# Retiming the schedule of the w_out block-sum steps inside the second half of the input-projection job loop

A Trainium2 kernel in Tile, reviewed for correctness before it was run.

## The reference

~~~python
import math
import jax, jax.numpy as jnp
from jax import lax
import numpy as np
D_MODEL = 1024
BATCH = 1
SEQ = 2048
DEPTH = 1
D_MIX = D_MODEL
GLA_WIDTH = D_MIX // 2
GLA_HEADS = 4
GLA_DK = GLA_WIDTH // 2 // GLA_HEADS
GLA_DV = GLA_WIDTH // GLA_HEADS
GLA_RANK = 16
GLA_TAU = 16.0
GLA_CHUNK = 64
DSA_WIDTH = D_MIX - GLA_WIDTH
DSA_HEADS = 8
DSA_DH = DSA_WIDTH // DSA_HEADS
DSA_PATTERN = ((128, 1), (512, 4), (2048, 16))
DSA_BLOCK = 128
REL_BUCKETS = 32
REL_MAX_DIST = 2048
D_FF = 4 * D_MODEL
EPS = 1e-6
NEG = -1e30
IN_SPLITS = (
    GLA_HEADS * GLA_DK,
    GLA_HEADS * GLA_DK,
    GLA_WIDTH,
    GLA_WIDTH,
    GLA_RANK,
    DSA_WIDTH,
    DSA_WIDTH,
    DSA_WIDTH,
)
D_IN = sum(IN_SPLITS)
kernel_name = "hymba_gla_dilated_swa_block"
def rmsnorm(x, g):
    xf = x.astype(jnp.float32)
    y = xf * lax.rsqrt(jnp.mean(xf * xf, axis=-1, keepdims=True) + EPS)
    return (y * g.astype(jnp.float32)).astype(x.dtype)
def t5_bucket(dist):
    max_exact = REL_BUCKETS // 2
    n = np.maximum(dist, 0)
    large = max_exact + (np.log(np.maximum(n, 1) / max_exact)
                         / math.log(REL_MAX_DIST / max_exact)
                         * (REL_BUCKETS - max_exact)).astype(np.int32)
    large = np.minimum(large, REL_BUCKETS - 1)
    return np.where(n < max_exact, n, large).astype(np.int32)
def gla_mixer(q, k, v, glog):
    B, S, H, dk = q.shape
    dv = v.shape[-1]
    C = GLA_CHUNK
    n = S // C
    f32 = jnp.float32
    q = (q.astype(f32) * dk ** -0.5).reshape(B, n, C, H, dk)
    k = k.astype(f32).reshape(B, n, C, H, dk)
    v = v.astype(f32).reshape(B, n, C, H, dv)
    b = jnp.cumsum(glog.astype(f32).reshape(B, n, C, H, dk), axis=2)
    b_last = b[:, :, -1]
    q_dec = q * jnp.exp(b)
    k_inv = k * jnp.exp(-b)
    k_end = k * jnp.exp(b_last[:, :, None] - b)
    causal = jnp.tril(jnp.ones((C, C), dtype=bool))
    att = jnp.einsum('bnihk,bnjhk->bnhij', q_dec, k_inv)
    att = jnp.where(causal, att, 0.0)
    o_intra = jnp.einsum('bnhij,bnjhv->bnihv', att, v)
    inc = jnp.einsum('bnjhk,bnjhv->bnhkv', k_end, v)
    def step(state, inp):
        decay, upd = inp
        return decay[..., None] * state + upd, state
    _, s_prev = lax.scan(step, jnp.zeros((B, H, dk, dv), f32),
                         (jnp.exp(b_last).swapaxes(0, 1), inc.swapaxes(0, 1)))
    s_prev = s_prev.swapaxes(0, 1)
    o_inter = jnp.einsum('bnihk,bnhkv->bnihv', q_dec, s_prev)
    return (o_intra + o_inter).reshape(B, S, H, dv)
def dilated_branch(q, k, v, rel_bias, window, dilation):
    B, S, H, Dh = q.shape
    L = DSA_BLOCK
    span = window // dilation
    unit = dilation * L
    Sp = -(-S // unit) * unit
    n = Sp // dilation
    nb = n // L
    f32 = jnp.float32
    def to_sub(t):
        t = jnp.pad(t, ((0, 0), (0, Sp - S), (0, 0), (0, 0)))
        return t.reshape(B, n, dilation, H, Dh).transpose(0, 2, 3, 1, 4)
    def band(t):
        tb = jnp.pad(t, ((0, 0), (0, 0), (0, 0), (L, 0), (0, 0))).reshape(B, dilation, H, nb + 1, L, Dh)
        return jnp.concatenate([tb[:, :, :, :-1], tb[:, :, :, 1:]], axis=4)
    qb = to_sub(q).reshape(B, dilation, H, nb, L, Dh)
    kb = band(to_sub(k))
    vb = band(to_sub(v))
    steps = L + np.arange(L)[:, None] - np.arange(2 * L)[None, :]
    in_band = (steps >= 0) & (steps <= span)
    key_idx = np.arange(nb)[:, None, None] * L + np.arange(2 * L)[None, None, :] - L
    mask = jnp.asarray(in_band[None] & (key_idx >= 0))
    bias = jnp.transpose(rel_bias[t5_bucket(steps * dilation)], (2, 0, 1)).astype(f32)
    s = jnp.einsum('bdhcqe,bdhcke->bdhcqk', qb, kb).astype(f32) + bias[:, None]
    s = jnp.where(mask, s, NEG)
    m = jnp.max(s, axis=-1, keepdims=True)
    p = jnp.exp(s - m)
    den = jnp.sum(p, axis=-1, keepdims=True)
    o = jnp.einsum('bdhcqk,bdhcke->bdhcqe', p, vb.astype(f32)) / den
    lse = (m + jnp.log(den))[..., 0]
    o = o.reshape(B, dilation, H, n, Dh).transpose(0, 3, 1, 2, 4).reshape(B, Sp, H, Dh)[:, :S]
    lse = lse.reshape(B, dilation, H, n).transpose(0, 3, 1, 2).reshape(B, Sp, H)[:, :S]
    return o, lse
def dilated_mixer(q, k, v, rel_bias):
    q = q * DSA_DH ** -0.5
    outs, lses = [], []
    for window, dilation in DSA_PATTERN:
        o, lse = dilated_branch(q, k, v, rel_bias, window, dilation)
        outs.append(o)
        lses.append(lse)
    w = jax.nn.softmax(jnp.stack(lses, axis=0), axis=0)
    return jnp.sum(w[..., None] * jnp.stack(outs, axis=0), axis=0)
def setup_inputs(seed: int = 0) -> dict:
    key = jax.random.key(seed)
    ks = jax.random.split(key, 16)
    f32 = jnp.float32
    nrm = lambda k, shape, scale: jax.random.normal(k, shape, f32) * scale
    return {
        "x": jax.random.normal(ks[0], (BATCH, SEQ, D_MODEL), f32),
        "attn_norm_g": 1.0 + nrm(ks[1], (DEPTH, D_MODEL), 0.02),
        "w_in": nrm(ks[2], (DEPTH, D_MODEL, D_IN), D_MODEL ** -0.5),
        "gla_gate_w2": nrm(ks[3], (DEPTH, GLA_RANK, GLA_HEADS * GLA_DK), GLA_RANK ** -0.5),
        "gla_gate_b": nrm(ks[4], (DEPTH, GLA_HEADS * GLA_DK), 0.1),
        "gla_norm_g": 1.0 + nrm(ks[5], (DEPTH, GLA_WIDTH), 0.02),
        "rel_bias": nrm(ks[6], (REL_BUCKETS, DSA_HEADS), 0.1),
        "w_out": nrm(ks[7], (DEPTH, D_MIX, D_MODEL), D_MIX ** -0.5),
        "mlp_norm_g": 1.0 + nrm(ks[8], (DEPTH, D_MODEL), 0.02),
        "w_ff1": nrm(ks[9], (DEPTH, D_MODEL, D_FF), D_MODEL ** -0.5),
        "w_ff2": nrm(ks[10], (DEPTH, D_FF, D_MODEL), D_FF ** -0.5),
        "final_norm_g": 1.0 + nrm(ks[11], (D_MODEL,), 0.02),
    }
def reference(x, attn_norm_g, w_in, gla_gate_w2, gla_gate_b, gla_norm_g, rel_bias,
              w_out, mlp_norm_g, w_ff1, w_ff2, final_norm_g):
    B, S, _ = x.shape
    split_at = [int(i) for i in np.cumsum(IN_SPLITS)[:-1]]
    h = x
    for l in range(DEPTH):
        nx = rmsnorm(h, attn_norm_g[l])
        proj = jnp.einsum('bsd,dp->bsp', nx, w_in[l])
        gq, gk, gv, gr, glow, dq, dk_, dv_ = jnp.split(proj, split_at, axis=-1)
        gate_pre = (jnp.einsum('bsr,rk->bsk', glow, gla_gate_w2[l]) + gla_gate_b[l]).astype(jnp.float32)
        glog = jax.nn.log_sigmoid(gate_pre) / GLA_TAU
        o_a = gla_mixer(gq.reshape(B, S, GLA_HEADS, GLA_DK),
                        gk.reshape(B, S, GLA_HEADS, GLA_DK),
                        gv.reshape(B, S, GLA_HEADS, GLA_DV),
                        glog.reshape(B, S, GLA_HEADS, GLA_DK))
        o_a = o_a * lax.rsqrt(jnp.mean(o_a * o_a, axis=-1, keepdims=True) + EPS)
        o_a = o_a * gla_norm_g[l].astype(jnp.float32).reshape(GLA_HEADS, GLA_DV)
        o_a = o_a.reshape(B, S, GLA_WIDTH) * jax.nn.silu(gr.astype(jnp.float32))
        o_b = dilated_mixer(dq.reshape(B, S, DSA_HEADS, DSA_DH),
                            dk_.reshape(B, S, DSA_HEADS, DSA_DH),
                            dv_.reshape(B, S, DSA_HEADS, DSA_DH),
                            rel_bias).reshape(B, S, DSA_WIDTH)
        mixed = jnp.concatenate([o_a, o_b], axis=-1).astype(h.dtype)
        h = h + jnp.einsum('bsm,md->bsd', mixed, w_out[l])
        nm = rmsnorm(h, mlp_norm_g[l])
        a = jnp.square(jax.nn.relu(jnp.einsum('bsd,df->bsf', nm, w_ff1[l])))
        h = h + jnp.einsum('bsf,fd->bsd', a, w_ff2[l])
    return rmsnorm(h, final_norm_g)
_drawn_inputs = setup_inputs
def setup_inputs(seed=0):
    import zlib
    import numpy as np
    out = dict(_drawn_inputs(seed))
    spreads = {}
    factors = {'attn_norm_g': 2.97,
     'gla_gate_b': 3.05,
     'gla_norm_g': 6.558,
     'rel_bias': 6.869,
     'mlp_norm_g': 10.689,
     'final_norm_g': 7.989}
    for name, (base, spread) in spreads.items():
        noise = np.random.default_rng([zlib.crc32(name.encode()), seed]).standard_normal(out[name].shape)
        drawn = base * np.exp(spread * noise) if base else spread * noise
        out[name] = __import__('jax').numpy.asarray(drawn.astype(out[name].dtype))
    for name, factor in factors.items():
        out[name] = (out[name] * factor).astype(out[name].dtype)
    return out
~~~

## The kernel before

This version passed the check below.

Parts that the change does not touch are left out, as marked.

~~~python
import math
from contextlib import ExitStack
import numpy as np
import concourse.bass as bass
import concourse.tile as tile
from concourse import mybir
from concourse.masks import make_identity
F32 = mybir.dt.float32
FR = mybir.dt.float32r
I32 = mybir.dt.int32
AF = mybir.ActivationFunctionType
OP = mybir.AluOpType
AX = mybir.AxisListType
S = 2048
D = 1024
NT = S // 128
HT = NT // 2
CH = D // 128
FF = 4096
EPS = 1e-6
BIG = 3e38
NEG = 1e30
GQ, GK, GV, GR, DQ, DK, DV = 0, 256, 512, 1024, 1552, 2064, 2576
DIL = (1, 4, 16)
SLOT = 2112
AHEAD, LAG = 3, 2
SUMS_WO = [a + k for a in (88, 95, 102, 109) for k in (0, 4, 5, 6)]
OTHER = [7, 9, 10, 11, 12, 13] + [14 * k + n for k in (1, 2, 3) for n in (0, 8, 10, 11, 12, 13)]
G0, GE = 8, 56
BANKS = {"a": 2, "c": 3, "d": 2, "o": 1}
SUMS = """14 = a00 + a02
9 = a00 - a20
16 = a12 + 14
20 = a02 + a12
t0 = a10 + 16
13 = a31 - a30
25 = a11 + a31
4 = a21 + a23
15 = a30 - 25
17 = t0 + 15
10 = a20 - a21
8 = a00 - 10
t1 = a03 + a13
23 = a01 + t1
24 = t1 + 8
21 = a11 + 23
t2 = a13 + a33
7 = a23 + t2
3 = a32 - t2
5 = a21 + 7
18 = a12 + 3
6 = a30 + 5
t3 = a01 + a03
19 = t3 - 3
t0 = a32 - 5
t1 = a22 + t0
11 = a02 - t1
12 = a20 + t1"""
SUMS = [line.split() for line in SUMS.splitlines()]
EARLY, LATE = 5, 12
SINGLE = {0: "a10", 1: "a13", 2: "a32", 22: "a01"}
PRODUCTS = """1 . =00 +01 | +11
1 . =31 | -01 +11 -31
1 . =20 +30 | -20 +30
1 . +21 | +00 -10
1 c +31 | +21
1 c -01 -11 | +31
-1 c =01 +11 | -31
1 c -21 -31 | -21
1 . +10 -30 | +01 +20
-1 c +00 |
1 . =01 -21 | +01
-1 c =20 | +20
1 c =21 | +21
1 . =11 | +31
1 . =21 | +01
1 c =11 -00 | -30
-1 c =00 +21 | -11
1 c =00 | +10 -11
1 c =20 +21 | +10
1 . =30 | +00
1 c =00 -20 | -00 -20
-1 c =10 +11 | -01
1 . =10 -30 | +00
1 c +11 | +01 -10
1 c -31 | -01
1 c =00 +10 | +30"""
def _product(line):
    left, right = line.split("|")
    sign, chained, *parts = left.split()
    read = lambda w: (w[0], int(w[1]), int(w[2]))
    return float(sign), chained == "c", [read(w) for w in parts], [read(w) for w in right.split()]
PRODUCTS = [_product(line) for line in PRODUCTS.splitlines()]
NPH = len(PRODUCTS)
RESIDUAL = {(0, 1): 5, (3, 0): 6, (0, 0): 7, (1, 0): 8, (3, 1): 9, (2, 1): 10, (1, 1): 11, (2, 0): 14}
MADE = [int(w[0]) for w in SUMS if w[0][0] != "t"]
AT = {p: i for i, p in enumerate(MADE + list(SINGLE))}
def emit(tc, a, stop=99):
    nc = tc.nc
    V, A, G, T, SP = nc.vector, nc.scalar, nc.gpsimd, nc.tensor, nc.sync
    es = ExitStack()
    const = es.enter_context(tc.tile_pool(name="const", bufs=1))
    up = es.enter_context(tc.tile_pool(name="up", bufs=1))
    psum = es.enter_context(tc.tile_pool(name="psum", bufs=1, space=bass.MemoryType.PSUM))
    dram = es.enter_context(tc.tile_pool(name="dram", bufs=1, space=bass.MemoryType.DRAM))
    def ps(tag):
        return psum.tile([128, 512], F32, name="ps_" + tag, tag=tag, bufs=BANKS[tag])
    def slot(name, dt=F32, n=SLOT):
        return up.tile([128, SLOT], dt, name=name, tag="u", bufs=25)[:, :n]
    def view(t, shape):
        n = int(np.prod(shape))
        names = "abcd"[:len(shape)]
        return t[:, :n].rearrange(f"p ({' '.join(names)}) -> p {' '.join(names)}", **dict(zip(names, shape)))
    def bcast_row(ap, n):
        return bass.AP(tensor=ap.tensor, offset=ap.offset, ap=[[0, 128], [1, n]])
    def mm3(out, sh, sl, mh, ml, first, last, **kw):
        T.matmul(out, sh, mh, start=first, stop=False, **kw)
        T.matmul(out, sl, mh, start=False, stop=False, **kw)
        T.matmul(out, sh, ml, start=False, stop=last, **kw)
    def token_rows(ap, c, row, width=D):
        return bass.AP(tensor=ap.tensor, offset=ap.offset + c * 128 * row,
                       ap=[[row, 16], [16 * row, 8], [1, width]])
    A.preload_act_table_set("natural_log_exp_and_others")
    ident = const.tile([128, 128], F32, name="ident")
    make_identity(nc, ident)
    perm = const.tile([128, 128], F32, name="perm")
    G.memset(perm, 0.0)
    G.affine_select(out=perm, in_=perm, compare_op=OP.not_equal, fill=1.0, base=0, pattern=[[-1, 16], [-16, 8]],
                    channel_multiplier=1)
    pair = const.tile([128, 2], F32, name="pair")
    eps, mhalf = pair[:, 0:1], pair[:, 1:2]
    V.memset(eps, EPS)
    V.memset(mhalf, -0.5)
    stats = const.tile([128, 48], F32, name="stats")
    gn = stats[:, 44:]
    stat_at = [0]
    def stat(n=1):
        if stat_at[0] + n > 44:
            stat_at[0] = 0
        s = stats[:, stat_at[0]:stat_at[0] + n]
        stat_at[0] += n
        return s
    def rstd_of(ssq, width, n=1, bias=eps):
        r = stat(n)
        A.activation(r, ssq, AF.Ln, bias=bias, scale=1.0 / width)
        A.activation(r, r, AF.Exp, scale=-0.5)
        return r
    def normed(src, dst, g):
        ss = stat()
        A.activation(dst, src, AF.Square, accum_out=ss)
        r = rstd_of(ss, D)
        V.scalar_tensor_tensor(dst, src, r, g, op0=OP.mult, op1=OP.mult)
    def split_transposed(src, dst, tags="cd"):
        for q in range(2):
            pv = view(ps(tags[q]), (4, 128))
            for k in range(4):
                T.transpose(pv[:, k, :], src[:, (4 * q + k) * 128:(4 * q + k + 1) * 128], ident)
            oh, ol = dst(q)
            A.activation(oh, pv, AF.Copy)
            V.tensor_tensor(ol, pv, oh.bitcast(F32), op=OP.subtract)
    def T_slots(name, n):
        return [[[view(slot(f"{name}{b}{q}{i}", FR), (4, 512)) for i in range(2)] for q in range(2)] for b in range(n)]
    def T_of(m, t):
        return lambda q: [m[t // 4][q][i][:, :, t % 4 * 128:t % 4 * 128 + 128] for i in range(2)]
    def T_at(m, c, b, cols=slice(0, 512)):
        return [m[b][c // 4][i][:, c % 4, cols] for i in range(2)]
    def log_sigmoid(e, p):
        A.activation(e, p, AF.Abs)
        A.activation(e, e, AF.Exp, scale=-1.0)
        A.activation(e, e, AF.Ln, bias=1.0)
        V.scalar_tensor_tensor(e, p, 0.0, e, op0=OP.min, op1=OP.subtract)
    gqD = dram.tile([2, 128, S], F32, name="gqD")
    gkD = dram.tile([2, 128, S], F32, name="gkD")
    gvD = dram.tile([S, 512], F32, name="gvD")
    srD = dram.tile([S, 512], F32, name="srD")
    glD = dram.tile([S, 256], F32, name="glD")
    qD = [dram.tile([128, 2, S], F32, name=f"qD{p}") for p in range(4)]
    kD = [dram.tile([128, 2, S], F32, name=f"kD{p}") for p in range(4)]
    vD = dram.tile([S, 512], F32, name="vD")
    vN = dram.tile([S, 512], F32, name="vN")
    boD = [[dram.tile([S, 132], F32, name=f"boD{p}_{b}") for b in range(2)] for p in range(4)]
    mixD = dram.tile([S, D], F32, name="mixD")
    hD = dram.tile([S, D], F32, name="hD")
    hTD = dram.tile([2, 7, 128, 4, 512], F32, name="hTD")
    actD = dram.tile([NPH, 128, 8, 2, 256], F32, name="actD")
    rowD = dram.tile([8, 3, 384], F32, name="rowD")
    rbD = [dram.tile([8, 128, 384], F32, name=f"rbD{d}") for d in range(3)]
    x2 = a["x"].rearrange("o s d -> (o s) d")
    misc = slot("misc", FR)
    gB = misc[:, :D].bitcast(F32)
    w2b, w2raw = misc[:, D + 512:D + 768], misc[:50, D + 768:D + 1024]
    gTs = [misc[:, D + 768 + 128 * i:D + 896 + 128 * i] for i in range(2)]
    small = const.tile([128, 96], F32, name="small")
    lows = [misc[:, 2 * D:2 * D + 50], small[:, :50].bitcast(FR)]
    GP = 1056
    xp, bp, acc = slot("xp"), slot("bp"), [slot("acc") for _ in range(3)]
    CX, c11, c12, c21, c22, last = [t[:, GP * q:GP * q + GP] for t in acc for q in range(2)]
    stg_ring = view(last, (4, 264))
    stg_at = [0]
    def stage():
        stg_at[0] = (stg_at[0] + 1) % 4
        return stg_ring[:, stg_at[0]]
    groups = [("dv", DV, 256), ("gr", GR, 264), ("dq", DQ, 128), ("dk", DK, 128), ("dq", DQ + 256, 128),
              ("dk", DK + 256, 128), ("gq", GQ, 128), ("gk", GK, 128), ("gv", GV, 256)]
    NG = len(groups)
    scales = {"dq": -0.125, "gq": 0.125}
    order, linked = (1, 2, 5, 6, 3, 7, 4), (1, 2, 6, 5, 7, 3, 4)
    chained = lambda g: groups[g % NG][2] == 128
    jobs = [(g, j) for g in range(2 * NG) for j in (linked if chained(g) else order)]
    swapped = [False, False]
    for g in range(2, 2 * NG):
        swapped.append(swapped[-1] == chained(g - 1))
    w_in = a["w_in"].rearrange("o (c p) n -> p (o c) n", p=128)
    raw_slots = [slot("wraw") for _ in range(2)]
    raws = [view(t, (2, 4, 264)) for t in raw_slots]
    combs = [slot("wcomb", FR) for _ in range(3)]
    TF = {j: [slot(f"tb{j}", FR) for _ in range(2 if j < 7 else 1)] for j in order}
    xt = slot("xt")
    TF[7].append(slot("wcomb", FR))
    TB = {j: [view(t, (4, 512)) for t in TF[j]] for j in order}
    xs = [t[:, D * q:D * q + D] for t in (xp, bp) for q in range(2)] + [c22[:, :D], last[:, :D]]
    xs += [xt[:, D * q:D * q + D] for q in range(2)]
    gD, wD = dram.tile([1, D], F32, name="gD"), dram.tile([17, 256], F32, name="wD")
    nTD = dram.tile([7, 4, 128, 512], F32, name="nTD")
    def raw_of(g, n):
        w = groups[g % NG][2]
        if w > 128:
# ... lines 228 to 269 left out
    FREE = {}
# ... lines 271 to 347 left out
    def block(n, k, t):
# ... lines 349 to 352 left out
        B = TB[((1, 2), (4, 3))[t // 4][k]]
        W = view(first_w[n][k], (2, 4, 256))
# ... lines 355 to 362 left out
    def product(at, i):
# ... lines 364 to 371 left out
        B, W = TB[j], comb(at, w)
# ... lines 373 to 459 left out
    X = {}
# ... lines 461 to 703 left out
    wsD = {j: dram.tile([2, 128, 2, 2, 512], F32, name=f"wsD{j}") for j in (1, 12)}
# ... lines 705 to 720 left out
    wtD = dram.tile([4, 128, 2 * D], F32, name="wtD")
# ... lines 722 to 739 left out
    for at in range(7, len(jobs)):
# ... lines 741 to 753 left out
        if back and at >= 7 * NG - 5:
            back.pop(0)()
            back.pop(0)()
        if at in SUMS_WO:
            next(of_sums)
        if at in OTHER:
# ... lines 760 to 838 left out
    class Unit:
# ... lines 840 to 842 left out
        def scores(self):
# ... lines 844 to 846 left out
            O = self.b.O
# ... lines 848 to 907 left out
    def combine_load(pr, half):
        ts, u = slice(8 * half, 8 * half + 8), slot("cmb")
        R = [view(u[:, 1056 * b:], (8, 132)) for b in range(2)]
# ... lines 911 to 913 left out
    def combine(pr, t0, n, loaded, X):
        ts = slice(t0, t0 + n)
        R = [outs[pr, 0][:, ts], *[r[:, t0 % 8:t0 % 8 + n] for r in loaded]]
        at = (small if t0 < 8 else gst["small"])[:, t0 // 4 % 2 * 48 if n == 4 else 0:]
        E, Z, M = view(at, (3, n, 2)), view(at[:, 6 * n:], (2, n, 2)), view(at[:, 10 * n:], (n, 2))
        nm = [r[:, :, 130:132] for r in R]
        den = [r[:, :, 0:130:129] for r in R]
        W = X if pr == 3 else G
# ... lines 922 to 1071 left out
    WO, WB = {}, {}
# ... lines 1073 to 1168 left out
    NU = len(units)
# ... lines 1170 to 1289 left out
    NP = FF // 256
# ... lines 1291 to 1340 left out
    def product1(at):
# ... lines 1342 to 1350 left out
        X = xs1[0][:, 512 * par:512 * par + 512]
# ... lines 1352 to 1356 left out
        B, W = TB[j], combs0[at % 4]
# ... lines 1358 to 1503 left out
    LAST = 4 * NPH
# ... lines 1505 to 1649 left out
    for ph, (_, chained, _, _) in enumerate(PRODUCTS):
        if not chained:
            held2[ph % 2] = [ps(t) for t in ("acdc", "adco")[ph % 2]]
        P = held2[ph % 2]
# ... lines 1654 to 1698 left out
_INS = ["x", "attn_norm_g", "w_in", "gla_gate_w2", "gla_gate_b", "gla_norm_g", "rel_bias", "w_out",
        "mlp_norm_g", "w_ff1", "w_ff2", "final_norm_g"]
def build(nc, inputs, stop=99):
# ... lines 1702 to 1705 left out
    for name, v in arrays.items():
        aps[name] = nc.dram_tensor(name, v.shape, mybir.dt.from_np(v.dtype), kind="ExternalInput").ap()
    aps["out"] = nc.dram_tensor("out", (1, S, D), F32, kind="ExternalOutput").ap()
# ... lines 1709 to 1719 left out
~~~

## The change

The input projection runs as a list of jobs, and side work is threaded between them at chosen job numbers. `SUMS_WO` lists the jobs at which the generator `of_sums` advances by one step, arranged as four rounds with steps at offsets 0, 4, 5 and 6. The change starts the first round at job 86 instead of 88 and packs the rounds closer, so that this side work ends at job 109 instead of 115 and leaves the last jobs freer.

~~~diff
--- before.py
+++ after.py
@@ -23,9 +23,9 @@
 GQ, GK, GV, GR, DQ, DK, DV = 0, 256, 512, 1024, 1552, 2064, 2576
 DIL = (1, 4, 16)
 SLOT = 2112
 AHEAD, LAG = 3, 2
-SUMS_WO = [a + k for a in (88, 95, 102, 109) for k in (0, 4, 5, 6)]
+SUMS_WO = [a + k for a in (86, 91, 97, 103) for k in (0, 4, 5, 6)]
 OTHER = [7, 9, 10, 11, 12, 13] + [14 * k + n for k in (1, 2, 3) for n in (0, 8, 10, 11, 12, 13)]
 G0, GE = 8, 56
 BANKS = {"a": 2, "c": 3, "d": 2, "o": 1}
 SUMS = """14 = a00 + a02
~~~

## The check

The check is the build for the chip, then a run in the instruction-level simulator with its race detector on. The run must end, and the outputs must be finite and agree with the reference within bounds. The ways it can end:

A. it passes
B. a data race: two accesses to the same memory (SBUF, PSUM or DRAM) that nothing orders, a PSUM bank conflict among them
C. a semaphore race: a wait that different increments can meet, or an increment or clear that is not ordered with a wait and can change what the wait sees
D. deadlock or hang: instructions wait on each other for ever, whether the build finds the cycle, the simulator stops, or the run times out
E. NaN or inf turns up in an output or on the way
F. wrong values: finite, but they differ from the reference by more than the check allows
G. a read of memory that was never written or still holds another tile's data, or an access out of bounds
H. the build refuses the kernel: no space, an operand or instruction that the hardware rules do not allow, or a check of the builder such as low-precision accumulation
I. the chip stops the program with an error

## The review, before the run

The edit changes no operand, shape or tile. It changes only the job numbers at which `if at in SUMS_WO: next(of_sums)` fires, so the first thing to count is how often it fires.

**Step count (highest risk).** `NG` is 9, and `jobs` has 2 x 9 x 7 = 126 entries. The loop `for at in range(7, len(jobs))` therefore visits 7 to 125 once each.

The old bases 88, 95, 102 and 109 with offsets (0, 4, 5, 6) give these jobs:
- 88, 92, 93, 94
- 95, 99, 100, 101
- 102, 106, 107, 108
- 109, 113, 114, 115

These are sixteen different jobs, so the generator advances sixteen times.

The new bases 86, 91, 97 and 103 give these jobs:
- 86, 90, 91, 92
- 91, 95, 96, 97
- 97, 101, 102, 103
- 103, 107, 108, 109

Jobs 91, 97 and 103 each appear twice. The test is list membership in an `if` with one `next`, so a repeated number still advances once. The distinct jobs are 86, 90, 91, 92, 95, 96, 97, 101, 102, 103, 107, 108 and 109, which makes thirteen. Three steps are lost.

**What the lost steps are.** The body of `of_sums` is not shown. Four rounds of "0, then 4, 5, 6" look like one load followed by three compute or store steps. `wtD = dram.tile([4, 128, 2 * D], ...)` has four matching slabs.

Thirteen steps would complete three rounds and only the first step of the fourth. The last slab, or its share of the sums, would then never be written. A later load of it takes DRAM that nothing wrote, which the simulator holds as NaN. The w_out product needs that load for `h` and the output. Tile cannot repair this, because the producing instructions were never emitted.

The only rescue is a drain of `of_sums` after the loop or further `next` calls in hidden code. The visible code shows neither, and the old list had exactly sixteen distinct entries in four complete rounds.

**Load-to-use distance.** The generator is sequential, so a lost call also shifts the later phases. The jobs become L 86, 90, 91, 92; L 95, 96, 97, 101; L 102, 103, 107, 108; L 109. Rounds two and three now load one job before the first sum instead of four. Tile's semaphores still order load and sum, so this costs time only.

**Slot pressure.** The `u` tag has 25 slots of 2112 fp32, which is 211,200 bytes per partition. The visible const tiles add about 1.6 KiB, so SBUF is nearly full, but the edit adds no tile. A first write moved two jobs earlier could meet a slot whose readers come later. The chained groups 11 to 16 cover jobs 77 to 118, so both schedules lie in the same stretch. A deadlock is possible but unlikely.

**Overwriting a shared buffer.** If the sums borrow space in `raws` through fixed views, the old phase (load at position 4 of a group, sums at positions 1 to 3 of the next) may have been aligned with the raw-weight refill. Positions 2, 6 and 0 could then overwrite live weights in program order and give finite wrong values. The hidden lines leave this open.

**Safe.**
- `next` cannot raise `StopIteration`, because there are fewer calls than before.
- All new jobs are at or above 7 and below 126, so none falls outside the loop.
- `OTHER` ends at job 55 and does not overlap.
- Visible PSUM tags and `BANKS` are untouched, and no accumulation flag changes.
- Races and semaphores: no manual semaphore is visible, and Tile orders tile accesses.
- Numerics of the sums that do run are unchanged.

**Least trusted place:** the membership test against a list with three repeated entries, and the reader of the fourth round's result. The remaining doubt is whether hidden code drains the generator, and whether the fault surfaces as a NaN or as an unwritten read.

Chances: A 0.19, B 0.01, C 0.01, D 0.06, E 0.36, F 0.08, G 0.23, H 0.05, I 0.01.

Forecast: E

## The result

The version produced NaN or inf.

~~~text
NonfiniteError: wtD_823 has 131072 nan elements, 100%
~~~

## The repair

A later version passed the same check. Against the failing version:

~~~diff
--- before.py
+++ after.py
@@ -18,19 +18,19 @@
 CH = D // 128
 FF = 4096
 EPS = 1e-6
 BIG = 3e38
 NEG = 1e30
 GQ, GK, GV, GR, DQ, DK, DV = 0, 256, 512, 1024, 1552, 2064, 2576
 DIL = (1, 4, 16)
 SLOT = 2112
 AHEAD, LAG = 3, 2
-SUMS_WO = [a + k for a in (86, 91, 97, 103) for k in (0, 4, 5, 6)]
+SUMS_WO = [a + k for a in (85, 91, 97, 103) for k in (0, 3, 4, 5)]
 OTHER = [7, 9, 10, 11, 12, 13] + [14 * k + n for k in (1, 2, 3) for n in (0, 8, 10, 11, 12, 13)]
 G0, GE = 8, 56
 BANKS = {"a": 2, "c": 3, "d": 2, "o": 1}
 SUMS = """14 = a00 + a02
 9 = a00 - a20
 16 = a12 + 14
 20 = a02 + a12
 t0 = a10 + 16
 13 = a31 - a30
~~~

## Why

**The fault.** One line causes it: `SUMS_WO = [a + k for a in (86, 91, 97, 103) for k in (0, 4, 5, 6)]`. It is read through `if at in SUMS_WO:` followed by one `next(of_sums)`. The enclosing loop, `for at in range(7, len(jobs)):`, visits each job number once. A number that appears twice in the list therefore advances the generator once.

A round spans offsets 0 to 6, so a next base at least 7 later rules out a shared job. The old bases 88, 95, 102 and 109 are 7 apart. The new ones are 5, 6 and 6 apart:
- 86 + 5 = 91, the base of round two
- 91 + 6 = 97, the base of round three
- 97 + 6 = 103, the base of round four

The sixteen list entries hold thirteen distinct jobs: 86, 90, 91, 92, 95, 96, 97, 101, 102, 103, 107, 108, 109. The version that passed held sixteen. The last three advances never happen, and the instructions behind them are never emitted.

**The message.** `wtD` is declared `[4, 128, 2 * D]`, which is 4 x 128 x 2048 elements. The tool reports `131072 nan elements, 100%`, and 131072 = 128 x 1024. That is as many elements as half of one slab, all of them NaN. The simulator fills memory that was never written with NaN, so this fits a region whose writing step was among the three lost ones.

**Late or early steps are ruled out.** Compared one by one with the passing schedule, none of the thirteen steps runs at a later job, so no reader overtook a delayed writer. In the repaired schedule each of these thirteen steps runs earlier still, at 85, 88, 89, 90, 91 and so on, and that version passes. Starting early is therefore not the harm. The missing steps are.

**The repair.** `SUMS_WO = [a + k for a in (85, 91, 97, 103) for k in (0, 3, 4, 5)]` gives 85, 88, 89, 90; 91, 94, 95, 96; 97, 100, 101, 102; 103, 106, 107, 108. These are sixteen distinct jobs. Both edits on the line matter: offsets that end at 5 fit bases 6 apart, and base 85 is needed because 86 + 5 would again be 91. This cures the fault, since all sixteen advances are emitted again, and the work still ends early, at job 108. No other line changes.

**Not settled.** The body of `of_sums` and the readers of `wtD` are left out. The evidence does not show which part of `wtD` was read, whether more of it was also unwritten, or whether a round is one load and three sums.

## On a chip

Yes, harm is to be expected: by the code, three generator steps are never emitted, so on a chip the reader of `wtD` would take whatever bytes that DRAM held before and carry them on. Only the NaN fill belongs to the simulator. What stale bytes a chip would hold is not shown, so the result could be finite and wrong without any error.

## The review in hindsight

The review was right in cause and letter. The deciding step was to write out all sixteen entries and set them against the form of the test: "The test is list membership in an `if` with one `next`, so a repeated number still advances once." From there, thirteen steps against sixteen led to part of `wtD` never being written.

It also named what could have rescued the code, a drain of `of_sums` after the loop or further `next` calls in hidden code. The run shows that no such drain or call filled the reported region in time.

"The last slab, or its share of the sums" went a little beyond the evidence. The message covers 131072 elements, as many as half a slab, and does not say which ones.

The side suspicion that moved positions might overwrite raw weights could not be closed from the lines printed. The NaN result and the repair, which moves the steps earlier still and passes, give it no support.

## What to carry to other kernels

When a schedule is a list of trip numbers tested with `in`, expand the list and count distinct values against the number of steps the generator must take. Rounds whose offsets run from 0 to k cannot share a number when neighbouring bases are at least k + 1 apart; with closer bases, compare the expanded numbers one by one. A builder generator that is advanced too few times raises no Python error by itself: the missing instructions are simply not emitted, and the sign may come only later, for instance as a read of unwritten memory.
